# A change to a kernel

A Trainium2 kernel in Tile. Each change is traced through the code before it is run; then its result is given, and at the end why.

## The inputs

From the reference program:

~~~python
D_MODEL = 1024
BATCH = 1
SEQ = 1024
DEPTH = 1
MIX_WIDTH = D_MODEL
N_MIXERS = 4
GROUP_WIDTH = MIX_WIDTH // N_MIXERS
ATT_HEADS = 4
ATT_VDIM = GROUP_WIDTH // ATT_HEADS
ATT_QK = ATT_VDIM // 2
Q_BLOCK = 128
CONV_WIDTH = 31
CONV_GROUPS = 4
FNET_GROUPS = 4
SGU_CHUNK = 128
SGU_GROUPS = 4
D_FF = 4 * D_MODEL
EPS = 1e-6
A_COLS = 3 * GROUP_WIDTH
B_COLS = 2 * GROUP_WIDTH
C_COLS = GROUP_WIDTH
D_COLS = 2 * GROUP_WIDTH
IN_COLS = A_COLS + B_COLS + C_COLS + D_COLS
kernel_name = "hybrid_parallel_mixer_encoder"
_first_inputs = setup_inputs
_narrow_inputs = setup_inputs
~~~

The reference program's inputs, by name, type and shape:

~~~text
x: float32 [1, 1024, 1024]
norm1_g: float32 [1, 1024]
w_in: float32 [1, 1024, 2048]
lam_q1: float32 [1, 32]
lam_k1: float32 [1, 32]
lam_q2: float32 [1, 32]
lam_k2: float32 [1, 32]
subln_g: float32 [1, 64]
conv_dw_w: float32 [1, 31, 256]
conv_dw_b: float32 [1, 256]
conv_ln_g: float32 [1, 256]
conv_ln_b: float32 [1, 256]
conv_pw_w: float32 [1, 256, 256]
conv_pw_b: float32 [1, 256]
fnet_w: float32 [1, 4, 64, 64]
fnet_b: float32 [1, 256]
sgu_ln_g: float32 [1, 256]
sgu_ln_b: float32 [1, 256]
sgu_w: float32 [1, 4, 128, 128]
sgu_b: float32 [1, 4, 128]
w_out: float32 [1, 1024, 1024]
norm2_g: float32 [1, 1024]
w_up: float32 [1, 1024, 4096]
w_down: float32 [1, 4096, 1024]
final_g: float32 [1024]
~~~

## The kernel

This version passes the check below. Parts that the changes do not touch are left out, as marked.

~~~python
import math
from contextlib import ExitStack
import numpy as np
import concourse.bass as bass
import concourse.tile as tile
from concourse import mybir
from concourse.masks import make_identity
F32 = mybir.dt.float32
F32R = mybir.dt.float32r
BF16 = mybir.dt.bfloat16
AF = mybir.ActivationFunctionType
ALU = mybir.AluOpType
AX = mybir.AxisListType
PSUM = bass.MemoryType.PSUM
DRAM = bass.MemoryType.DRAM
P = 128
S = 1024
D = 1024
NB = 8
HEADS = 4
TAPS = 31
PAD = 15
DFF = 4096
EPS = 1e-6
SCALE = 32 ** -0.5
LAM_INIT = 0.8 - 0.6 * math.exp(-0.3 * 0)
HALF = math.sqrt(0.5)
NVEC = 77
class Trunk:
    def __init__(self, ctx, tc, io):
        self.tc, self.nc, self.io = tc, tc.nc, io
        self.sb = ctx.enter_context(tc.tile_pool(name="sb", bufs=1))
        self.ps = ctx.enter_context(tc.tile_pool(name="ps", bufs=1, space=PSUM))
        self.dr = ctx.enter_context(tc.tile_pool(name="dr", bufs=1, space=DRAM))
        self.n = 0
        self.turn = 0
        self.wturn = 0
        self.shared = False
        self.pinned = False
        self.ticks = 0
        self.side = {}
        self.fillers = []
    def t(self, tag, shape, dt=F32, bufs=1):
        self.n += 1
        return self.sb.tile(shape, dt, tag=tag, name=f"{tag}_{self.n}", bufs=bufs)
    def big(self):
        self.n += 1
        return self.ps.tile([P, 1024], F32, tag="big", name=f"big_{self.n}", bufs=2)
    def sm(self, tag="sm"):
        self.n += 1
        return self.ps.tile([P, 512], F32, tag=tag, name=f"{tag}_{self.n}", bufs=3 if tag == "sm" else 1)
    def bank(self, tags):
        self.turn += 1
        return self.sm(tags[self.turn % len(tags)])
    def small(self, w, bufs=8):
        return self.t(f"c{w}", [P, w], F32, bufs=bufs)
    def at(self, tick, *fns):
        self.side.setdefault(tick, []).extend(fns)
    def tick(self):
        for f in self.side.pop(self.ticks, []):
            f()
        self.ticks += 1
    def fill(self, n=1):
        for _ in range(n):
            if self.fillers:
                self.fillers.pop(0)()
    def mm(self, *a, **k):
        self.tc.keep_in_program_order(self.nc.tensor.matmul(*a, **k))
    def tr(self, out, in_):
        self.tc.keep_in_program_order(self.nc.tensor.transpose(out, in_, self.ident))
    def split(self, src, hi, lo, eng=None):
        self.pin(self.nc.scalar.copy(hi, src))
        self.pin((eng or self.nc.vector).tensor_tensor(lo, src, hi.bitcast(F32), op=ALU.subtract))
    def pin(self, inst):
        if self.pinned:
            self.tc.keep_in_program_order(inst)
    def mm3(self, out, lh, ll, rh, rl, start, stop):
        self.mm(out, lh, rh, start=start, stop=False)
        self.mm(out, lh, rl, start=False, stop=False)
        self.mm(out, ll, rh, start=False, stop=stop)
    def power(self, out, in_, w):
        self.pin(self.nc.gpsimd.tensor_tensor(out, in_, self.mhalf[:, :w], op=ALU.pow))
    def rstd_of(self, ss, n, w=1):
        v = self.small(w)
        self.pin(self.nc.vector.tensor_scalar(v, ss, 1.0 / n, EPS, op0=ALU.mult, op1=ALU.add))
        r = self.small(w)
        self.power(r, v, w)
        return r
    def biased(self, src, b, hi, lo):
        self.nc.scalar.activation(hi, src, AF.Identity, bias=b)
        self.nc.vector.scalar_tensor_tensor(lo, src, b, hi.bitcast(F32), op0=ALU.add, op1=ALU.subtract)
    def wslots(self):
        if not self.shared:
            self.wturn ^= 1
        return [f"W{4 * self.wturn + x}" for x in range(4)]
    def weights(self, dram, j):
        slots = self.wslots()
        w, todo = [], []
        for h in range(2):
            hi = self.t(slots[h], [P, 4, 256], F32R)
            lo = self.t(slots[2 + h], [P, 4, 256], F32R)
            st = self.t("stg", [P, 4, 256], F32, bufs=3)
            self.pin(self.nc.sync.dma_start(st, dram[j, :, 4 * h:4 * h + 4, :]))
            todo.append(lambda eng=self.nc.gpsimd, st=st, hi=hi, lo=lo: self.split(st, hi, lo, eng))
            w += [(hi[:, k, :], lo[:, k, :]) for k in range(4)]
        return w, todo
    def constants(self):
        nc, io = self.nc, self.io
        self.ident = self.t("ident", [P, P])
        make_identity(self.tc.nc, self.ident)
        self.mhalf = self.t("mhalf", [P, 32])
        nc.vector.memset(self.mhalf, -0.5)
        self.vec = self.t("vec", [P, NVEC])
        nc.sync.dma_start(self.vec, io["vec"])
        self.identb = self.t("identb", [P, P], BF16)
        nc.vector.tensor_copy(self.identb, self.ident)
        self.fold = self.t("fold", [P, 64])
        nc.vector.tensor_copy(self.fold[0:64], self.ident[0:64, 0:64])
        nc.vector.tensor_copy(self.fold[64:128], self.ident[64:128, 64:128])
        self.diag = self.t("diag", [P, HEADS, P], BF16)
        nc.gpsimd.dma_start(self.diag, io["diag"])
        v = self.vec
        self.dw_w = [v[:, 0:31], v[:, 31:62]]
# ... lines 124 to 130 left out
        self.qst = self.dr.tile([8, 112, S], F32, name="qst", tag="qst")
        self.kst = self.dr.tile([8, 112, S], F32, name="kst", tag="kst")
        self.vst = self.dr.tile([HEADS, P, NB, P], F32, name="vst", tag="vst")
    def bias_rows(self):
        keep = self.tc.keep_in_program_order
        for m in range(8):
            keep(self.nc.sync.dma_start(self.qst[m, 96:112, :], self.io["qbias"][m // 2]))
            keep(self.nc.sync.dma_start(self.kst[m, 96:112, :], self.io["kbias"]))
    def lam(self):
        nc, io = self.nc, self.io
        lv = self.t("lamv", [P, 4, 32])
        keep = self.tc.keep_in_program_order
        keep(nc.sync.dma_start(lv, io["lamv"].partition_broadcast(P)))
        keep(nc.vector.tensor_tensor(lv[:, 0:2, :], lv[:, 0:2, :], lv[:, 2:4, :], op=ALU.mult))
        d = self.small(2)
        nc.vector.tensor_reduce(d, lv[:, 0:2, :], axis=AX.X, op=ALU.add)
        e = self.small(2)
        nc.scalar.activation(e, d, AF.Exp)
        self.neglam = self.t("neglam", [P, 1])
        nc.vector.tensor_scalar(self.neglam, e[:, 1:2], -LAM_INIT, None, op0=ALU.add)
        nc.vector.tensor_tensor(self.neglam, self.neglam, e[:, 0:1], op=ALU.subtract)
    def norm(self, xt, xn, gain):
        nc = self.nc
        ss = self.small(1)
        self.pin(nc.scalar.activation(xn, xt, AF.Square, accum_out=ss))
        r = self.rstd_of(ss, D)
        self.pin(nc.vector.scalar_tensor_tensor(xn, xt, r, gain, op0=ALU.mult, op1=ALU.mult))
    def transposed(self, tags):
        return [[self.t(tags[2 * q + x], [P, 2, 512], F32R) for x in range(2)] for q in range(4)]
    def xb(self, x, k, tb):
        return self.xt[tb // 4][k // 2][x][:, k % 2, tb % 4 * P:tb % 4 * P + P]
    def transpose_in(self, xn, tb, qs, banks):
        pvs = [pt.rearrange("p (k t) -> p k t", k=2) for pt in banks]
        for q, pv in zip(qs, pvs):
            for i, x in enumerate(xn):
                for k in range(2):
                    c = 2 * q + k
                    self.tr(pv[:, k, i * P:(i + 1) * P], x[:, c * P:(c + 1) * P])
        ts = slice(tb % 4 * P, tb % 4 * P + 2 * P)
        for q, pv in zip(qs, pvs):
            hi, lo = self.xt[tb // 4][q]
            self.split(pv, hi[:, :, ts], lo[:, :, ts])
    def columns(self):
        w = self.ahead
        if self.groups:
            self.ahead, todo = self.weights(self.io["w_in"], self.groups.pop(0))
            for f in todo:
                f()
        return w
    def cols_transposed(self, w, j):
        out = self.big()
        cs = slice(j * P, j * P + P)
        for h in range(2):
            ts = slice(512 * h, 512 * h + 512)
            for k in range(8):
                hi, lo = self.xt[h][k // 2]
                self.mm3(out[:, ts], w[k][0][:, cs], w[k][1][:, cs], hi[:, k % 2, :], lo[:, k % 2, :], k == 0, k == 7)
                if k % 4 == 3:
                    self.tick()
        return out
    def cols_tokens(self, w, tb):
        out = self.sm()[:, 0:256]
        for k in range(8):
            self.mm3(out, self.xb(0, k, tb), self.xb(1, k, tb), w[k][0], w[k][1], k == 0, k == 7)
        return out
    def phase_x(self):
        nc, io = self.nc, self.io
        self.xt = [self.transposed([f"X{8 * h + x}" for x in range(8)]) for h in range(2)]
        xt = [self.t(f"T{tb}", [P, D]) for tb in range(NB)]
        xn = [self.t(f"T{8 + tb}", [P, D]) for tb in range(NB)]
        gain = self.t("gain", [P, D])
        self.pinned = True
        for tb in range(NB):
            self.pin(nc.sync.dma_start(xt[tb], io["x"][tb * P:(tb + 1) * P, :]))
            if tb == 1:
                self.pin(nc.sync.dma_start(gain, io["norm1_g"].partition_broadcast(P)))
                w, todo = self.weights(io["w_in"], self.groups.pop(0))
        for tb in (0, 1):
            self.norm(xt[tb], xn[tb], gain)
        todo[0]()
        for g in (0, 2, 4, 6):
# ... lines 212 to 216 left out
            pt = self.big()
            banks = [pt[:, :512], pt[:, 512:], self.sm("av"), self.sm()]
            self.transpose_in(xn[g:g + 2], g, range(4), banks)
            if g == 0:
# ... lines 221 to 229 left out
    def mixer_d_u(self, w, tbs):
        if self.ticks == 0:
            self.u = [self.t(f"T{17 + h}", [P, 4, 256]) for h in range(2)]
        for tb in tbs:
            pt = self.cols_tokens(w, tb)
            self.pin(self.nc.scalar.copy(self.u[tb // 4][:, tb % 4, :], pt))
            self.tick()
    def mixer_d_v(self):
        nc, io = self.nc, self.io
# ... lines 239 to 244 left out
        for tb in range(NB):
# ... lines 246 to 265 left out
    def mixer_d_load(self):
        nc, io = self.nc, self.io
        self.sguw = self.t("T15", [P, 2, 4, P], F32R)
        st = self.t("stg", [P, 4, P], F32, bufs=3)
        nc.sync.dma_start(st, io["sgu_wT"])
        self.split(st, self.sguw[:, 0], self.sguw[:, 1])
    def mixer_d_gate(self, g):
        nc = self.nc
        pt = self.bank(("av", "sm"))
        ps = pt.rearrange("p (n c) -> p n c", n=8)
        gs = slice(64 * g, 64 * g + 64)
        for h in range(2):
            self.mm3(ps[:, 4 * h:4 * h + 4, :], self.sguw[:, 0, g, :], self.sguw[:, 1, g, :],
                     self.vh[h][:, :, gs], self.vl[h][:, :, gs], True, True)
        for h in range(2):
            ug = self.u[h][:, :, gs]
            nc.vector.scalar_tensor_tensor(ug, ps[:, 4 * h:4 * h + 4, :], self.sgu_b[g], ug, op0=ALU.add, op1=ALU.mult)
    def mixer_d_out(self, c, h):
        if c == h == 0:
            tags = ["T7", "T8", "T5", "T6"]
            self.yd = [[self.t(tags[2 * i + x], [P, S], F32R) for x in range(2)] for i in range(2)]
        pt = self.bank(("av", "sm"))
        for i in range(4):
            self.tr(pt[:, i * P:(i + 1) * P], self.u[h][:, i, c * P:(c + 1) * P])
        ts = slice(512 * h, 512 * h + 512)
        self.split(pt, self.yd[c][0][:, ts], self.yd[c][1][:, ts])
# ... lines 292 to 307 left out
    def conv_tap(self, c, j):
        nc, z = self.nc, self.z[c]
        if j == 0:
            self.acc.append(self.t(f"T{3 + c}", [P, S]))
            nc.vector.tensor_scalar(self.acc[c], z[:, 0:S], self.dw_w[c][:, 0:1], self.dw_b[c], op0=ALU.mult, op1=ALU.add)
        else:
            nc.vector.scalar_tensor_tensor(self.acc[c], z[:, j:j + S], self.dw_w[c][:, j:j + 1], self.acc[c],
                                           op0=ALU.mult, op1=ALU.add)
    def mixer_b_load(self):
        nc, io = self.nc, self.io
        self.pw = self.t("T1", [P, 2, 2, 256], F32R)
        st = self.t("stg", [P, 2, 256], F32, bufs=3)
        nc.sync.dma_start(st, io["conv_pw_w"])
        self.split(st, self.pw[:, 0], self.pw[:, 1])
# ... lines 322 to 326 left out
        pt = self.sm("av")
# ... lines 328 to 343 left out
    def mixer_b_silu(self, c, h):
        nc = self.nc
        if c == h == 0:
            self.zh = [self.t(f"T{12 + i}", [P, S], F32R) for i in range(2)]
            self.zl = [self.t(f"T{3 + i}", [P, S], F32R) for i in range(2)]
        pt = self.bank(("av", "sm"))
        for i in range(4):
            self.tr(pt[:, i * P:(i + 1) * P], self.xc[h][:, i, c * P:(c + 1) * P])
        z2 = self.sq.rearrange("p a b c -> p (a b c)")[:, 512 * (c % 2):512 * (c % 2) + 512]
        nc.scalar.activation(z2, pt, AF.Silu, bias=self.ln_b[c], scale=self.ln_g[c])
        ts = slice(512 * h, 512 * h + 512)
        self.split(z2, self.zh[c][:, ts], self.zl[c][:, ts])
    def mixer_b_out(self, c, h):
        if c == h == 0:
            tags = ["T17", "T18", "T9", "T10"]
            self.yb = [[self.t(tags[2 * i + x], [P, S], F32R) for x in range(2)] for i in range(2)]
        pt = self.sm()
        ts = slice(512 * h, 512 * h + 512)
        cs = slice(c * P, c * P + P)
        for k in range(2):
            self.mm3(pt, self.pw[:, 0, k, cs], self.pw[:, 1, k, cs], self.zh[k][:, ts], self.zl[k][:, ts], k == 0, k == 1)
        self.biased(pt, self.pw_b[c], self.yb[c][0][:, ts], self.yb[c][1][:, ts])
# ... lines 366 to 383 left out
    def v_cols(self):
        nc = self.nc
        w = self.columns()
        for tb in range(NB):
            pt = self.cols_tokens(w, tb)
            vv = self.t("avs", [P, HEADS, P], F32R, bufs=2)
            src = pt.rearrange("p (h c) -> p h c", h=HEADS)
            self.split(src, vv[:, :, 0:64], vv[:, :, 64:128])
            nc.sync.dma_start(self.vst[:, :, tb, :].rearrange("h p x -> p h x"), vv.bitcast(F32))
            self.tick()
    def mixer_c_cols(self):
        w = self.columns()
        tags = ["T9", "T10", "T11", "T12"]
        self.ct = [[self.t(tags[2 * c + x], [P, S], F32R) for x in range(2)] for c in range(2)]
        for c in range(2):
            ps = self.cols_transposed(w, c)
            self.split(ps, self.ct[c][0], self.ct[c][1])
    def mixer_c_load(self):
        nc, io = self.nc, self.io
        self.fc = self.t("T14", [P, 2, P], F32R)
        nc.gpsimd.dma_start(self.fc, io["dft_ch"])
        self.nyq = self.t("nyq", [P, 2], F32R)
        nc.gpsimd.dma_start(self.nyq, io["nyq"])
    def mixer_c_channels(self, q):
        if q == 0:
            self.x1 = [self.t(("T13", "T0")[h], [P, 4, 256]) for h in range(2)]
        pt = self.sm()
        for i in range(2):
            ts = slice((2 * q + i) * P, (2 * q + i + 1) * P)
            for c in range(2):
                self.mm3(pt[:, 256 * i + c * P:256 * i + (c + 1) * P], self.ct[c][0][:, ts], self.ct[c][1][:, ts],
                         self.fc[:, 0, :], self.fc[:, 1, :], True, True)
        self.nc.scalar.copy(self.x1[q // 2][:, 2 * (q % 2):2 * (q % 2) + 2, :], pt.rearrange("p (i c) -> p i c", i=2))
    def mixer_c_eight(self):
        nc, io = self.nc, self.io
# ... lines 419 to 421 left out
        da = self.t("T10", [P, 4, 256])
        tt(sa, x1[0], x1[1], op=ALU.add)
        tt(da, x1[0], x1[1], op=ALU.subtract)
        em = self.t("T14", [P, 4, 256])
        c0 = self.t("T17", [P, 4, 256])
        c1 = self.t("T18", [P, 4, 256])
        tt(em[:, 0:2, :], sa[:, 0:2, :], sa[:, 2:4, :], op=ALU.add)
        tt(c0[:, 2:4, :], sa[:, 0:2, :], sa[:, 2:4, :], op=ALU.subtract)
        tt(c0[:, 0, :], em[:, 0, :], em[:, 1, :], op=ALU.add)
        tt(c0[:, 1, :], em[:, 0, :], em[:, 1, :], op=ALU.subtract)
        self.csh = [self.t(x, [P, 4, 256], F32R) for x in ("T11", "T12")]
        self.csl = [self.t(x, [P, 4, 256], F32R) for x in ("T13", "T0")]
        self.split(c0, self.csh[0], self.csl[0])
        tt(em[:, 2, :], da[:, 1, :], da[:, 3, :], op=ALU.subtract)
        tt(em[:, 3, :], da[:, 1, :], da[:, 3, :], op=ALU.add)
        stt(c1[:, 0, :], em[:, 2, :], HALF, da[:, 0, :], op0=ALU.mult, op1=ALU.add)
        stt(c1[:, 1, :], em[:, 2, :], -HALF, da[:, 0, :], op0=ALU.mult, op1=ALU.add)
        stt(c1[:, 2, :], em[:, 3, :], HALF, da[:, 2, :], op0=ALU.mult, op1=ALU.add)
        stt(c1[:, 3, :], em[:, 3, :], HALF, da[:, 2, :], op0=ALU.mult, op1=ALU.subtract)
        self.split(c1, self.csh[1], self.csl[1])
        self.tabs = []
        for i, tag in enumerate(("T15", "T16", "T19", "T20")):
            tb = self.t(tag, [P, 2, 8, 64], F32R)
            nc.gpsimd.dma_start(tb, io["dft_pos"][i])
            self.tabs.append(tb)
        fw = self.fw = self.t("T14", [P, 2, 2, 256], F32R)
        self.fwn = self.t("gain", [P, 2, 256], F32R)
        raw = self.t("stg", [P, 4, 256], F32, bufs=3)
        nc.sync.dma_start(raw[0:66], io["fnet_w4"])
        tt(raw[0:66, 0, :], raw[0:66, 0, :], raw[0:66, 1, :], op=ALU.add)
        tt(raw[0:62, 2, :], raw[0:62, 3, :], raw[0:62, 2, :], op=ALU.subtract)
        self.split(raw[0:66, 0, :], fw[0:66, 0, 0, :], fw[0:66, 0, 1, :])
        self.split(raw[0:62, 2, :], fw[0:62, 1, 0, :], fw[0:62, 1, 1, :])
        for x in range(2):
            nc.vector.tensor_scalar(self.fwn[0:62, x, :], fw[0:62, 1, x, :].bitcast(F32), -1.0, None, op0=ALU.mult)
        self.ah = self.t("T17", [66, 2, 514], F32R)
        self.al = self.t("T18", [66, 2, 514], F32R)
# ... lines 459 to 462 left out
    def mixer_c_positions(self, pr, which):
# ... lines 464 to 466 left out
        cs = slice(pr * P + n0, pr * P + n0 + n)
        pv = self.sm().rearrange("p (r k) -> p r k", r=8)[0:n]
        tc, ts = self.tabs[2 * which], self.tabs[2 * which + 1]
        def stat(ref):
            i, j = ref
            return self.csh[i][:, j, cs], self.csl[i][:, j, cs]
        for r in (0, 4):
            self.mm3(pv[:, r, :], *stat(cosr[r]), tc[:, 0, r, :], tc[:, 1, r, :], True, True)
        for r in (2, 1, 3):
            rr = slice(r, 9 - r, 8 - 2 * r)
            self.mm3(pv[:, rr, :], *stat(cosr[r]), tc[:, 0, rr, :], tc[:, 1, rr, :], True, False)
            self.mm3(pv[:, rr, :], *stat(sinr[r]), ts[:, 0, rr, :], ts[:, 1, rr, :], False, True)
        hi, lo = ((self.ah, self.al), (self.bh, self.bl))[which]
        self.split(pv.rearrange("p r k -> p k r"), hi[:, pr, 0:512].rearrange("p (k r) -> p k r", r=8),
                   lo[:, pr, 0:512].rearrange("p (k r) -> p k r", r=8))
        if which == 0:
            pn = self.sm("av")[0:n, 0:2]
            lh, ll = stat(cosr[0])
            self.mm(pn, lh, self.nyq, start=True, stop=False)
            self.mm(pn, ll, self.nyq, start=False, stop=True)
            self.split(pn, hi[:, pr, 512:514], lo[:, pr, 512:514])
    def mixer_c_out(self, pr, half):
        if pr == half == 0:
            tags = ["T15", "T11", "T19", "T20"]
            self.yc = [[self.t(tags[2 * c + x], [P, S], F32R) for x in range(2)] for c in range(2)]
        fw = self.fw
        ws = slice(pr * P, pr * P + P)
        ks = slice(half, half + 512)
        pt = self.sm()
        self.mm3(pt, fw[0:66, 0, 0, ws], fw[0:66, 0, 1, ws], self.ah[:, pr, ks], self.al[:, pr, ks], True, False)
        m = fw[:, 1] if half == 0 else self.fwn
        self.mm3(pt, m[0:62, 0, ws], m[0:62, 1, ws], self.bh[:, pr, ks], self.bl[:, pr, ks], False, True)
        os = slice(0, 512) if half == 0 else slice(1023, 511, -1)
        self.biased(pt, self.fn_b[pr], self.yc[pr][0][:, os], self.yc[pr][1][:, os])
    def load_k(self, h, tags):
        self.ks[h] = []
        for m in range(2):
            kt = self.t(tags[m], [112, S], F32R, bufs=3 if tags[m] == "stg" else 1)
            self.nc.sync.dma_start(kt.bitcast(F32), self.kst[2 * h + m])
            self.ks[h].append(kt)
    def load_v(self, h):
        v = self.t(f"X{4 + h % 2}", [P, NB, P], F32R)
        self.nc.sync.dma_start(v.bitcast(F32), self.vst[h])
        self.vs[h] = v
    def load_q(self, h, half, tag):
        self.qt[h] = self.t(tag, [112, 2, 512], F32R, bufs=3 if tag == "stg" else 1)
        self.nc.sync.dma_start(self.qt[h].bitcast(F32), self.qst[2 * h:2 * h + 2, :, 512 * half:512 * half + 512].rearrange("m r t -> r m t"))
    def scores(self, n, step):
        nc = self.nc
        h, pr = 2 * (n // 8) + n % 2, n % 8 // 2
        i, m = divmod(step, 2)
        if step == 0:
            if n == 0:
                self.load_k(0, ("stg", "stg"))
                self.load_q(0, 0, "stg")
            else:
                if n == 2 or pr == 0:
                    self.load_k(h, (f"X{2 * (h % 2)}", f"X{2 * (h % 2) + 1}"))
                if n == 2 or pr % 2 == 0:
                    self.load_q(h, pr // 2, f"X{6 + h % 2}")
                if pr == 0:
                    self.load_v(h)
            self.st[n] = dict(h=h, pr=pr, sums=[None, None], rec=[None, None], w=[[None, None], [None, None]])
        st = self.st[n]
        qb = 2 * pr + i
        if m == 0:
            st["sums"][i] = self.small(2)
        sc = self.big()
        q = self.qt[h][:, m, (qb % 4) * P:(qb % 4 + 1) * P]
        for kh in range(2):
            own = qb - 4 * kh
            if not 0 <= own < 4:
                parts = [(0, 4)]
            else:
                parts = [x for x in ((0, own), (own, own + 1), (own + 1, 4)) if x[0] < x[1]]
            for x, y in parts:
                cs = slice(512 * kh + P * x, 512 * kh + P * y)
                dg = x == own and y == own + 1
                self.mm(sc[:, cs], q, self.ks[h][m][:, cs], start=True, stop=not dg)
                if dg:
                    self.mm(sc[:, cs], self.identb, self.diag[:, h, :], start=False, stop=True)
        nm = self.small(1)
        nc.vector.tensor_reduce(nm, sc, axis=AX.X, op=ALU.max, negate=True)
        if m == 0:
            tag = self.p1.pop(0)
            self.p1.append(tag)
        else:
            tag = f"W{4 + qb % 4}"
        p = self.t(tag, [P, S])
        nc.scalar.activation(p, sc, AF.Exp, bias=nm, accum_out=st["sums"][i][:, m:m + 1])
        st["w"][i][m] = p
        if m == 1:
            self.combine(n, i)
    def combine(self, n, i):
        nc = self.nc
        st = self.st[n]
        sums = st["sums"][i]
        rec = st["rec"][i] = self.small(2)
        nc.vector.reciprocal(rec, sums)
        cc = self.small(1)
        nc.vector.scalar_tensor_tensor(cc, sums[:, 0:1], self.neglam, rec[:, 1:2], op0=ALU.mult, op1=ALU.mult)
        p1, p2 = st["w"][i]
        if i == 1:
            nc.vector.scalar_tensor_tensor(p1, p2, cc, p1, op0=ALU.mult, op1=ALU.add)
        else:
            nc.gpsimd.tensor_scalar(p2, p2, cc, 0.0, op0=ALU.mult, op1=ALU.add)
            nc.gpsimd.tensor_tensor(p1, p1, p2, op=ALU.add)
    def turned(self, n, kp):
        st = self.st[n]
        pv = self.sm().rearrange("p (k q) -> p k q", k=2)
        for i in range(2):
            for kk in range(2):
                kb = 2 * kp + kk
                self.tr(pv[:, kk, i * P:(i + 1) * P], st["w"][i][0][:, kb * P:(kb + 1) * P])
        wt = self.t(("X12", "X13")[kp % 2], [P, 2, 2, 256], F32R)
        self.split(pv, wt[:, 0], wt[:, 1])
        st["wt"] = st.get("wt", []) + [wt]
    def apply(self, n, kp):
        st = self.st[n]
        if kp == 0:
            st["av"] = self.sm("av")
        av, v, wt = st["av"], self.vs[st["h"]], st["wt"][kp]
        for kk in range(2):
            kb = 2 * kp + kk
            if kb > 0:
                self.mm(av[0:64, 0:256], v[:, kb, 0:64], wt[:, 1, kk, :], start=False, stop=False)
            self.mm(av[:, 0:256], v[:, kb, :], wt[:, 0, kk, :], start=kb == 0, stop=kb == 7)
            if kb == 0:
                self.mm(av[0:64, 0:256], v[:, kb, 0:64], wt[:, 1, kk, :], start=False, stop=False)
        if kp == 3:
            st["avs"] = self.t("avs", [P, 256], F32, bufs=2)
            self.nc.scalar.copy(st["avs"], av[:, 0:256])
    def heads_out(self, n):
        nc = self.nc
        st = self.st[n]
        po = self.sm()
        for i in range(2):
            self.mm(po[:, 64 * i:64 * i + 64], st["avs"][:, i * P:(i + 1) * P], self.fold, start=True, stop=True)
        ss = self.small(2)
        oo = self.t("oo", [P, P], F32, bufs=2)
        nc.scalar.copy(oo, po[:, 0:P])
        junk = self.t("junk", [P, P], F32)
        for i in range(2):
            nc.scalar.activation(junk[:, 64 * i:64 * i + 64], oo[:, 64 * i:64 * i + 64], AF.Square,
                                 scale=st["rec"][i][:, 0:1], accum_out=ss[:, i:i + 1])
        st["oo"], st["r"] = oo, self.rstd_of(ss, 64, 2)
    def heads_scaled(self, n):
        st = self.st.pop(n)
        h, pr = st["h"], st["pr"]
        for i in range(2):
            qb = 2 * pr + i
            self.nc.vector.tensor_scalar(self.ya[qb // 4][:, qb % 4, 64 * h:64 * h + 64], st["oo"][:, 64 * i:64 * i + 64],
                                         st["rec"][i][:, 0:1], st["r"][:, i:i + 1], op0=ALU.mult, op1=ALU.mult)
    def attention(self):
        N = 4 * HEADS
        ahead = 6
        a = {pr: self.w_out_a(pr) for pr in range(4)}
        for n in range(N):
            for kp in range(4):
                m, step = divmod(4 * n + kp + ahead, 4)
                if m < N:
                    self.scores(m, step)
                self.turned(n, kp)
                if n > 0:
                    if kp == 1:
                        self.heads_out(n - 1)
                    if kp == 3:
                        self.heads_scaled(n - 1)
                if n < 10:
                    self.fill()
                elif n == 14:
                    if kp == 2:
                        for f in range(3):
                            self.up_weights(f)
                    if kp >= 2:
                        self.fillers += self.up_parts(0, 0)[2 * kp - 4:2 * kp - 2]
                    self.fill(3)
                else:
                    self.fill(1)
                if kp > 0:
                    self.apply(n, kp - 1)
            self.apply(n, 3)
            if n == 10:
                self.fillers += a[0]
            if n == 12:
                self.fillers += a[1]
            if n == 14:
                self.fillers += a[2]
        self.tail = a[3]
    def attended(self, pr):
        nc, ya = self.nc, self.ya
        pv = self.sm().rearrange("p (c q) -> p c q", c=2)
        for c in range(2):
            for i in range(2):
                qb = 2 * pr + i
                self.tr(pv[:, c, i * P:(i + 1) * P], ya[qb // 4][:, qb % 4, c * P:(c + 1) * P])
        yt = self.yt[pr] = self.t("stg", [P, 2, 2, 256], F32R, bufs=3)
        nc.scalar.activation(yt[:, 0], pv, AF.Copy, scale=self.subln_s)
        nc.vector.scalar_tensor_tensor(yt[:, 1], pv, self.subln_s, yt[:, 0].bitcast(F32), op0=ALU.mult, op1=ALU.subtract)
    def w_out_bcd(self):
        nc, io = self.nc, self.io
        tags = ["T0", "T1", "T2", "T3", "T4", "T12", "T13", "T16"]
        self.x2 = [None] * NB
        ys = self.yb + self.yc + self.yd
        box = {}
        def load(j):
            slots = self.wslots()
            box["w"] = []
            for h in range(2):
                hi = self.t(slots[h], [P, 3, 256], F32R)
                lo = self.t(slots[2 + h], [P, 3, 256], F32R)
                st = self.t("stg", [P, 3, 256], F32, bufs=3)
                nc.sync.dma_start(st, io["w_out"][j, :, 2 + 3 * h:5 + 3 * h, :])
                self.split(st, hi, lo, nc.gpsimd)
                box["w"] += [(hi[:, k, :], lo[:, k, :]) for k in range(3)]
        def part(j, tb):
            ts = slice(tb * P, tb * P + P)
            if j == 0:
                self.x2[tb] = self.t(tags[tb], [P, D])
                nc.sync.dma_start(self.x2[tb], io["x"][tb * P:(tb + 1) * P, :])
            pt, w = self.sm(), box["w"]
            for k in range(6):
                self.mm3(pt[:, :256], ys[k][0][:, ts], ys[k][1][:, ts], w[k][0], w[k][1], k == 0, k == 5)
            xs = self.x2[tb][:, 256 * j:256 * j + 256]
            nc.vector.tensor_tensor(xs, pt[:, :256], xs, op=ALU.add)
        pieces = []
        for j in range(4):
            pieces += [lambda j=j: load(j), lambda: None] + [lambda j=j, tb=tb: part(j, tb) for tb in range(NB)]
        return pieces + [self.w_out_a_weights]
    def w_out_a_weights(self):
        nc, io = self.nc, self.io
        slots = self.wslots()
        self.wa = []
        for k in range(2):
            hi = self.t(slots[k], [P, D], F32R)
            lo = self.t(slots[2 + k], [P, D], F32R)
            st = self.t("stg", [P, D], F32, bufs=3)
            nc.sync.dma_start(st.rearrange("p (j c) -> p j c", j=4), io["w_out"][:, :, k, :].rearrange("j p c -> p j c"))
            self.split(st, hi, lo, nc.gpsimd)
            self.wa.append((hi, lo))
        self.p1.remove("gain")
        self.gain = self.t("gain", [P, D])
        nc.sync.dma_start(self.gain, io["norm2_g"].partition_broadcast(P))
    def w_out_a(self, pr):
        nc = self.nc
        xn = []
        def rows(i, j):
            yt, wa = self.yt[pr], self.wa
            tb = 2 * pr + i
            ts = slice(i * P, i * P + P)
            pt = self.sm()
            cs = slice(512 * j, 512 * j + 512)
            for k in range(2):
                self.mm3(pt, yt[:, 0, k, ts], yt[:, 1, k, ts], wa[k][0][:, cs], wa[k][1][:, cs], k == 0, k == 1)
            nc.vector.tensor_tensor(self.x2[tb][:, cs], pt, self.x2[tb][:, cs], op=ALU.add)
            if j == 1:
                xn.append(self.t("stg", [P, D], F32, bufs=3))
                self.norm(self.x2[tb], xn[i], self.gain)
        def turn(q):
            if pr % 2 == 0 and q == 0:
                tags = (("T5", "T6", "T7", "T8", "T9", "T10", "T11", "T15"),
                        ("T17", "T18", "T19", "T20", "X0", "X1", "X4", "X6"))[pr // 2]
                self.xt[pr // 2] = self.transposed(tags)
            self.transpose_in(xn, 2 * pr, [q], [self.sm() if pr < 3 else self.bank(("sm", "av"))])
        return [lambda: self.attended(pr)] + [lambda i=i, j=j: rows(i, j) for i in range(2) for j in range(2)] + [lambda: None] * 1 + [
            lambda q=q: turn(q) for q in range(4)]
    def up_weights(self, f):
        i = f % 2
        tags = ("X2", "X3") if f == 2 else (f"W{4 + 2 * i}", f"W{5 + 2 * i}")
        wu = [self.t(tag, [P, 8, P], F32R) for tag in tags]
        st = self.t("stg", [P, 8, P], F32, bufs=3)
        self.nc.sync.dma_start(st, self.io["w_up"][f])
        self.split(st, wu[0], wu[1])
        self.wu[f] = wu
    def down_weights(self, f):
        i = f % 2
        wd = [self.t(f"W{2 * i + x}", [P, D], F32R) for x in range(2)]
        st = self.t("stg", [P, D], F32, bufs=3)
        self.nc.sync.dma_start(st, self.io["w_down"][f])
        self.split(st, wd[0], wd[1])
        self.wd[f] = wd
    def up(self, f, h, parts=range(4)):
        nc = self.nc
        if h == 0 and 0 in parts:
            if f == 2:
                self.ups[f] = [self.sm(), self.sm()]
            else:
                up = self.big()
                self.ups[f] = [up[:, 0:512], up[:, 512:1024], up]
        up, wu = self.ups[f], self.wu[f]
        for q in parts:
            hi, lo = self.xt[h][q]
            for k in (2 * q, 2 * q + 1):
                self.mm3(up[h], wu[0][:, k, :], wu[1][:, k, :], hi[:, k % 2, :], lo[:, k % 2, :], k == 0, k == 7)
        if h == 1:
            r = self.t(("X13", "X14")[f % 2], [P, S])
            if f == 2:
                for i in range(2):
                    nc.scalar.activation(r[:, 512 * i:512 * i + 512], up[i], AF.Relu)
            else:
                nc.scalar.activation(r, up[2], AF.Relu)
            nc.vector.tensor_tensor(r, r, r, op=ALU.mult)
            gh = self.t(f"X{7 + f % 3}", [P, S], F32R)
            gl = self.t(f"X{10 + f % 3}", [P, S], F32R)
            self.split(r, gh, gl)
            self.gs[f] = gh, gl
    def down(self, f, tb):
        ts = slice(tb * P, tb * P + P)
        for j in range(2):
            cs = slice(512 * j, 512 * j + 512)
            pt = self.bank(("sm", "sm", "sm", "av"))
            for i in range(2):
                g, d = self.gs[f + i], self.wd[f + i]
                self.mm3(pt, g[0][:, ts], g[1][:, ts], d[0][:, cs], d[1][:, cs], i == 0, i == 1)
            self.nc.vector.tensor_tensor(self.x2[tb][:, cs], pt, self.x2[tb][:, cs], op=ALU.add)
    def up_parts(self, f, h):
        return [lambda q=q: self.up(f, h, (q,)) for q in range(4)]
    def merged(self, a, b):
        out = []
        for i, x in enumerate(a):
            out += [x] + b[i * len(b) // len(a):(i + 1) * len(b) // len(a)]
        return out + (b if not a else [])
    def mlp(self):
        last = DFF // P - 2
        self.heads_out(15)
        self.fillers = self.merged(self.fillers, self.up_parts(1, 0))
        self.fill(3)
        self.heads_scaled(15)
        self.fill(len(self.fillers))
        self.fillers = self.merged(self.tail, self.up_parts(2, 0))
        self.fill(len(self.fillers))
        self.up(0, 1)
        self.up(1, 1)
        for f in range(0, last + 2, 2):
            for i in range(2):
                self.down_weights(f + i)
                if f < last and f + i > 0:
                    self.up_weights(f + 2 + i)
            if f == 0:
                self.up(2, 1)
            elif f < last:
                self.up(f + 2, 0)
            for tb in range(NB):
                self.down(f, tb)
                if f == last:
                    self.final(tb)
            if f < last:
                if f > 0:
                    self.up(f + 2, 1)
                self.up(f + 3, 0)
                self.up(f + 3, 1)
    def final(self, tb):
        nc, io = self.nc, self.io
        if tb == 0:
            self.gain = self.t("gain", [P, D])
            nc.sync.dma_start(self.gain, io["final_g"].partition_broadcast(P))
        o = self.t(("X2", "X3")[tb % 2], [P, D])
        self.norm(self.x2[tb], o, self.gain)
        nc.sync.dma_start(io["out"][tb * P:(tb + 1) * P, :], o)
    def run(self):
        self.constants()
        self.groups = [6, 4, 3, 7, 5, 0, 1, 2]
        for x in range(2 * TAPS):
            self.at(20 + 4 * x // 7, lambda x=x: self.conv_tap(x // TAPS, x % TAPS))
        self.at(26, self.mixer_d_load, self.mixer_c_load, self.bias_rows, self.lam)
        for g in range(4):
            self.at(39 + g, lambda g=g: self.mixer_d_gate(g))
        for x in range(4):
            self.at(43 + x, lambda x=x: self.mixer_d_out(x // 2, x % 2))
        for q in range(4):
            self.at(43 + q, lambda q=q: self.mixer_c_channels(q))
        self.at(46, self.mixer_c_eight)
        for x in range(4):
            self.at(52 + x, lambda x=x: self.mixer_c_positions(x // 2, x % 2))
        self.at(50, self.mixer_b_load)
        for x in range(4):
            self.at(56 + x, lambda x=x: self.mixer_c_out(x // 2, x % 2))
        for q in range(4):
            self.at(56 + q, lambda q=q: self.mixer_b_norm(q))
        for x in range(4):
            self.at(60 + x, lambda x=x: self.mixer_b_silu(x % 2, x // 2))
        for x in range(2):
            self.at(62 + x, lambda x=x: self.scores(0, x))
        self.phase_x()
        self.mixer_b_cols()
        self.mixer_d_v()
        self.mixer_c_cols()
        self.qk_cols(0)
        self.qk_cols(1)
        self.st, self.vs, self.ks, self.qt, self.yt = {}, {}, {}, {}, {}
        self.p1 = ["T14", "gain", "X8", "X9", "X10", "X11"]
        self.subln_s = self.t("sublns", [P, 1])
        self.nc.vector.tensor_scalar(self.subln_s, self.subln, 1.0 - LAM_INIT, None, op0=ALU.mult)
        self.v_cols()
        assert not self.side
        self.shared, self.wturn = True, 0
        self.load_v(0)
        self.ya = [self.t(("X14", "X15")[i], [P, 4, 256]) for i in range(2)]
        for x in range(4):
            self.scores(*divmod(2 + x, 4))
            self.mixer_b_out(x // 2, x % 2)
        self.fillers += self.w_out_bcd()
        self.wu, self.wd, self.ups, self.gs = {}, {}, {}, {}
        self.attention()
        self.shared = False
        self.mlp()
def _f32r(a):
    b = np.ascontiguousarray(a, np.float32).view(np.uint32).astype(np.uint64)
    b = (b + 0x7FF + ((b >> 12) & 1)) & 0xFFFFF000
    return b.astype(np.uint32).view(np.float32)
def _pair(a):
    hi = _f32r(a.astype(np.float32))
    lo = _f32r((a - hi.astype(np.float64)).astype(np.float32))
    return hi, lo
def _constants():
    c = {}
    ch = np.arange(64)[:, None]
    cos = np.cos(2 * np.pi * ch * np.arange(33) / 64)
    sin = np.sin(2 * np.pi * ch * np.arange(1, 32) / 64)
    m = np.zeros((128, 128))
    for g in range(2):
        m[64 * g:64 * g + 64, 33 * g:33 * g + 33] = cos
        m[64 * g:64 * g + 64, 66 + 31 * g:97 + 31 * g] = sin
    c["dft_ch"] = np.stack(_pair(m), 1)
    b = np.arange(128)[:, None, None]
    r = np.arange(8)[None, :, None]
    k = 8 * np.arange(64)[None, None, :] + r
    ang = 2 * np.pi * ((b * k) % 1024) / 1024
    sg = np.where(r > 4, 1.0, -1.0)
    tabs = [np.cos(ang), sg * np.sin(ang), np.sin(ang), -sg * np.cos(ang)]
    c["dft_pos"] = np.stack([np.stack(_pair(t / 256), 1) for t in tabs])
    c["nyq"] = np.repeat(((-1.0) ** np.arange(128) / 256)[:, None], 2, 1).astype(np.float32)
    slopes = [2.0 ** (-8.0 * (i + 1) / HEADS) for i in range(HEADS)]
    pos = np.arange(S)
    ind = (pos[None, :] // P == np.arange(NB)[:, None]).astype(np.float64)
    sign = np.sign(pos[None, :] // P - np.arange(NB)[:, None])
    c["kbias"] = np.concatenate([ind, ind * pos], 0).astype(np.float32)
    c["qbias"] = np.stack([np.concatenate([-s * sign * pos, s * sign], 0) for s in slopes]).astype(np.float32)
    d = np.abs(np.arange(P)[:, None] - np.arange(P)[None, :])
    c["diag"] = np.stack([-s * d for s in slopes], 1).astype(np.float32)
    return c
def _layouts(a):
    o = {}
    f = lambda n: np.asarray(a[n])
    o["x"] = f("x")[0]
    for n in ("norm1_g", "norm2_g"):
        o[n] = f(n)[0]
    o["final_g"] = f("final_g")
    for n in ("w_in", "w_out"):
        w = f(n)[0]
        o[n] = w.reshape(8, P, w.shape[1] // 256, 256).transpose(2, 1, 0, 3)
# ... lines 918 to 922 left out
    o["conv_pw_w"] = f("conv_pw_w")[0].reshape(2, P, 256).transpose(1, 0, 2)
    two = lambda n: f(n)[0].reshape(2, P).T
    dw = f("conv_dw_w")[0].reshape(TAPS, 2, P).transpose(2, 1, 0).reshape(P, 2 * TAPS)
    sub = np.tile(f("subln_g")[0], 2)[:, None]
# ... lines 927 to 930 left out
    for pr in range(2):
# ... lines 932 to 938 left out
    o["fnet_w4"] = w4.reshape(66, 4, 256)
    return {n: np.ascontiguousarray(v) for n, v in o.items()}
def kernel(**inputs):
    import concourse.bacc as bacc
    from concourse.bass_utils import run_bass_kernel_spmd
    nc = bacc.Bacc("TRN2", target_bir_lowering=False, num_devices=1)
    arrays, io = {}, {}
    for name, a in {**_layouts(inputs), **_constants()}.items():
        a = np.ascontiguousarray(a)
        arrays[f"in_{name}_dram"] = a
        io[name] = nc.dram_tensor(f"in_{name}_dram", a.shape, mybir.dt.from_np(a.dtype), kind="ExternalInput").ap()
    io["out"] = nc.dram_tensor("out_0_dram", (S, D), F32, kind="ExternalOutput").ap()
    with tile.TileContext(nc, schedule_with_timeline_sim=True) as tc, ExitStack() as ctx:
        Trunk(ctx, tc, io).run()
    r = run_bass_kernel_spmd(nc, [arrays], core_ids=[0])
    return r.results[0]["out_0_dram"].reshape(1, S, D)
~~~

## The check

Each version is built for the chip and then run in the instruction-level simulator with its race detector on. The run must end, and the outputs must be finite and agree with the reference within bounds. A version can fail by a data race, a semaphore race, a deadlock, NaN or inf, wrong values, a read of memory that it has not written, or a refusal by the build. The simulator fills memory that was never written with NaN and refuses most reads of bytes that still belong to an earlier tile. Tile gives a tile its slot at its first write; tiles of one tag take their slots in the order in which the code first writes them, while other ready work may be reordered; a deadlock over slots is found when the kernel is built. The race detector takes semaphore waits and drains, with what follows from them, as order. Queue order serves between TensorE's matmuls and transposes, except in the row-tile case below; on another engine it does not order a compute instruction's write after an earlier compute instruction's read, whatever the distance. It also counts as data races, when nothing orders them, two engines on one PSUM bank and 32-partition quadrant, reads included; two matmuls from different row tiles of one tiling mode into one bank and quadrant; and two Pool instructions in which different Q7 cores both read or both write the same 16 partitions, the cores being counted from each operand's start partition. A wait on an engine's compute instruction covers its earlier compute instructions. Most reads of SBUF or PSUM bytes last written under another tensor's name are refused, padding included.

## Change 1, to the kernel above

~~~diff
--- before.py
+++ after.py
@@ -628,7 +628,7 @@
                     self.scores(m, step)
                 self.turned(n, kp)
                 if n > 0:
-                    if kp == 1:
+                    if kp == 2:
                         self.heads_out(n - 1)
                     if kp == 3:
                         self.heads_scaled(n - 1)
~~~

### Trace

1. One hunk, in `attention`. `self.heads_out(n - 1)` moves from `kp == 1` to `kp == 2`; `heads_scaled(n - 1)` stays at `kp == 3`. The moved call touches PSUM tag `sm` (3 banks), tag `oo` (2 slots), tag `junk` (1), and tag `c2` through `ss = self.small(2)` and the two `small(w)` of `rstd_of(ss, 64, 2)`. It reads `st["avs"]` (2 slots), `self.fold` and `st["rec"]`.

2. Are the data still there? `avs` of block n-1 is written in `apply(n - 1, 3)`, at the end of the previous trip, and the next `avs` is written in `apply(n, 3)`, after `kp == 3`. At most two are live, so `avs` fits its 2 slots. `st` is popped only by `heads_scaled`, at `kp == 3`, after the new place. Both close.

3. PSUM `sm`: `po` is written by two matmuls and read by `nc.scalar.copy(oo, po[:, 0:P])`. At kp 2 it follows the `turned(n, 2)` tile, which is read by its split. `po` depends on `avs` and `fold` only, and its release on the copy into `oo`. `oo` of n-1 lives to `heads_scaled(n - 1)`, one trip before the next, so one or two slots suffice. No bank shortage appears here by itself.

4. Tag `c2`, 8 slots by `def small(self, w, bufs=8)`. Who takes a slot in attention? `st["sums"][i] = self.small(2)` at even steps; `rec = st["rec"][i] = self.small(2)` in `combine`, at odd steps; and `ss`, `v`, `r` in `heads_out`. A `sums` tile is last read by the `cc` instruction of its `combine`. A `rec` tile is last read by `heads_scaled` of its own block.

5. Which steps run where? `divmod(4 * n + kp + ahead, 4)` with `ahead = 6` gives kp 0: (n+1, 2); kp 1: (n+1, 3); kp 2: (n+2, 0); kp 3: (n+2, 1). Before attention, (0,0) to (1,1) were issued. Trip n=0: (1,2), (1,3), (2,0), (2,1), no `heads_out`. Trip n=1: (2,2), (2,3), (3,0), (3,1).

6. The old order at n=1 as a calibration. After (2,3): `rec` of blocks 0, 1 and 2, two each, make 6; both `sums` of block 2 are finished with. `ss` makes 7, `v` makes 8 while it reads `ss`. `ss` then frees, `r` makes 8 again while `power` reads `v`. Then `sums[0]` of block 3 takes the slot of `v`: 8. `rec[0]` of block 3 is a ninth, but it waits only for `heads_scaled(0)`, whose operands `oo`, `rec` and `r` are all already placed. That Vector work can be taken earlier, since after it nothing is owed to the waiting tile. The constant 8 is therefore exactly filled, and the old order has no cycle.

7. The new order at n=1. After (2,3) the same 6 `rec` tiles are live. At kp 2 `self.scores(3, 0)` comes first in the code, so `sums[0]` of block 3 is first written by the Exp `accum_out`: 7. Then `heads_out(0)`: the two Square activations write `ss`: 8. Next `tensor_scalar(v, ss, ...)` needs a ninth slot for `v`.

8. Can any of the eight be freed first? `ss` frees only after `v` is written, as this instruction is its reader. `sums[0]` of block 3 frees after `combine(3, 0)`, which must first write its `rec[0]`; that tile is later than `v` and `r` in the tag's first-write order, so it cannot go ahead. The two `rec` of block 0 free after `heads_scaled(0)`, which reads `r`, computed from `v`. The `rec` of blocks 1 and 2 free after `heads_scaled(1)` and `heads_scaled(2)`, both needing later `ss`, `v`, `r` tiles of the same tag. Every holder waits on `v`.

9. Could reordering rescue it? Putting `ss`, `v` and `r` before `sums[0]` would be the old order, but tiles of one tag are first written in code order. Other `c2` users such as `d` and `e` in `lam` finished long before; the left-out parts can only add users, not slots. The middle trip n=8 repeats the count with `rec` of 7, 8 and 9 plus `sums[0]` of 10. At n=14 and 15, where `m < N` fails, the pressure drops, but the cycle is met at n=1.

10. Values, races and operand legality are unchanged: the same instructions run on the same engines, and the order of the accesses is still tracked. The one certain fault is the nine-tile demand on the eight `c2` slots at `heads_out(0)`, independent of schedule. The forecast is a slot deadlock reported while the kernel is built.

Verdict before the run: it deadlocks (chance of passing: 4 in 100).

### Result

The version deadlocked.

~~~text
DeadlockException: Deadlock detected!
Tile X0_609_3544 (needed by I-3545, InstDMACopy from kernel.py::505) is waiting for a slot of tag 'X0' of pool 'sb' (bufs=1); all of that tag's slots are held by X0_366_2407.
Tile X1_610_3546 (needed by I-3547, InstDMACopy from kernel.py::505) is waiting for a slot of tag 'X1' of pool 'sb' (bufs=1); all of that tag's slots are held by X1_367_2409.
Tile X2_651_3749 (needed by I-3750, InstDMACopy from kernel.py::505) is waiting for a slot of tag 'X2' of pool 'sb' (bufs=1); all of that tag's slots are held by X2_331_2297.
Tile X3_652_3751 (needed by I-3752, InstDMACopy from kernel.py::505) is waiting for a slot of tag 'X3' of pool 'sb' (bufs=1); all of that tag's slots are held by X3_332_2299.
Tile X4_612_3550 (needed by I-3551, InstDMACopy from kernel.py::509) is waiting for a slot of tag 'X4' of pool 'sb' (bufs=1); all of that tag's slots are held by X4_313_2245.
Tile X5_654_3755 (needed by I-3756, InstDMACopy from kernel.py::509) is waiting for a slot of tag 'X5' of pool 'sb' (bufs=1); all of that tag's slots are held by X5_334_2303.
Tile X6_611_3548 (needed by I-3549, InstDMACopy from kernel.py::513) is waiting for a slot of tag 'X6' of pool 'sb' (bufs=1); all of that tag's slots are held by X6_447_2808.
Tile c2_415_2631 (needed by I-2632, InstTensorScalarPtr from kernel.py::85) is waiting for a slot of tag 'c2' of pool 'sb' (bufs=8); all of that tag's slots are held by c2_311_2239, c2_328_2283, c2_343_2333, c2_361_2389, c2_380_2468, c2_398_2563, c2_405_2603, c2_412_2625.
Tile X7_653_3753 (needed by I-3754, InstDMACopy from kernel.py::513) is waiting for a slot of tag 'X7' of pool 'sb' (bufs=1); all of that tag's slots are held by X7_490_2979.
Tile W0_557_3308 (needed by I-3312, InstTensorCopy from kernel.py::72) is waiting for a slot of tag 'W0' of pool 'sb' (bufs=1); all of that tag's slots are held by W0_460_2841.
[cut]
~~~

## Trying a fix

Steps 7 and 8 found it: `c2_415`, needed at kernel.py::85, is `v` in `rstd_of`, and the eight listed `c2` holders are six `rec` tiles, `sums[0]` and `ss`. Computing `v` and `r` inside `ss` supplies the missing slot, keeps `kp == 2` and takes no further SBUF.

~~~diff
--- before.py
+++ after.py
@@ -610,5 +610,7 @@
             nc.scalar.activation(junk[:, 64 * i:64 * i + 64], oo[:, 64 * i:64 * i + 64], AF.Square,
                                  scale=st["rec"][i][:, 0:1], accum_out=ss[:, i:i + 1])
-        st["oo"], st["r"] = oo, self.rstd_of(ss, 64, 2)
+        self.pin(nc.vector.tensor_scalar(ss, ss, 1.0 / 64, EPS, op0=ALU.mult, op1=ALU.add))
+        self.power(ss, ss, 2)
+        st["oo"], st["r"] = oo, ss
     def heads_scaled(self, n):
         st = self.st.pop(n)
~~~

At `heads_out(0)` the count is six `rec`, one `sums[0]` and one `ss`, exactly eight, and no further tile is asked for. The next `rec[0]` of block 3 still waits for `heads_scaled(0)`, but its operands are all placed by then, as in the old order. The same-address updates compute the same values. The remaining risk is a second slot cycle hidden by the cut part of the message; the printed counts show none. Chance of passing: 90 in 100.

The patched version passed the check.

The build now finds an order, and values and races pass; nothing was run on a chip. The patch cures the fault: `heads_out` asks for one `c2` tile instead of three, and the call stays at `kp == 2`. Nothing of the change is given up. The tag stays full, so `rec[0]` of a later block can still wait for `heads_scaled`. `rstd_of` is untouched for its other callers.

## Why change 1 failed

The deciding rule is the one in the check's description: tiles of one tag are first written in the order in which the code writes them, so a later tile cannot pass one that waits, and a cycle among the holders stops the build. Before the change, `if kp == 1:` put all three tiles of `heads_out` ahead of the `sums` tile that `self.scores(m, step)` takes at kp 2.

On a chip. The build stops while the instructions are being ordered, so no program exists and nothing reaches a chip.

The trace in hindsight. Steps 7 and 8 decided it, and they hold. Step 5's recount of which scores run where also holds. Step 6, that the old order fits in eight, is borne out by the starting version, which passes. The patched version supports the count again: with `v` and `r` kept inside `ss` and still eight slots, the later order builds. Step 9's claim for n = 8 was not tested by the failing build. Its remark on left-out lines, that they can only add users, was not needed for the result.

To carry over. When a call that takes tiles from a shared tag is moved past another user of that tag, recount the live tiles at the new place in code order, and check whether any holder can be released without the tile that waits.
